# A change to a kernel

A Trainium2 kernel in Tile for eight cores. Each change is traced through the code before it is run; then its result is given, and at the end why.

## The reference

~~~python
import jax, jax.numpy as jnp
from jax import lax
import numpy as np
D_MODEL = 1024
BATCH = 1
SEQ = 1024
DEPTH = 1
CHUNK = 64
HEAD_DIM = 64
N_HEADS_SB = 8
N_HEADS_FOX = 8
D_SB = N_HEADS_SB * HEAD_DIM
D_FOX = N_HEADS_FOX * HEAD_DIM
D_FF = 4 * D_MODEL
Q_BLOCK = 128
N_IN = 3 * D_SB + 3 * D_FOX + N_HEADS_FOX
N_MOD = 6
EPS = 1e-6
kernel_name = "hybrid_stickbreak_forgetting_adaln_block"
def rmsnorm(x, g):
    xf = x.astype(jnp.float32)
    y = xf * lax.rsqrt(jnp.mean(xf * xf, axis=-1, keepdims=True) + EPS)
    return (y * g.astype(jnp.float32)).astype(x.dtype)
def modulate(h, shift, scale):
    return h * (1.0 + scale[:, None, :]) + shift[:, None, :]
def to_heads(t, n_heads):
    b, s, _ = t.shape
    return t.reshape(b, s, n_heads, HEAD_DIM).transpose(0, 2, 1, 3)
def to_query_blocks(t):
    b, h, s, d = t.shape
    return t.reshape(b, h, s // Q_BLOCK, Q_BLOCK, d).transpose(2, 0, 1, 3, 4)
def from_query_blocks(o):
    nblk, b, h, qb, d = o.shape
    return o.transpose(1, 0, 3, 2, 4).reshape(b, nblk * qb, h * d)
def stick_breaking_attention(q, k, v):
    s_len = q.shape[2]
    scale = HEAD_DIM ** -0.5
    kf = k.astype(jnp.float32)
    vf = v.astype(jnp.float32)
    key_pos = jnp.arange(s_len)
    def block(args):
        qb, i = args
        q_pos = i * Q_BLOCK + jnp.arange(Q_BLOCK)
        z = jnp.einsum('bhqd,bhkd->bhqk', qb.astype(jnp.float32), kf) * scale
        valid = key_pos[None, :] < q_pos[:, None]
        log_1m_beta = jnp.where(valid, jax.nn.log_sigmoid(-z), 0.0)
        suffix = lax.cumsum(log_1m_beta, axis=3, reverse=True) - log_1m_beta
        w = jnp.where(valid, jnp.exp(jax.nn.log_sigmoid(z) + suffix), 0.0)
        return jnp.einsum('bhqk,bhkd->bhqd', w, vf)
    out = lax.map(block, (to_query_blocks(q), jnp.arange(s_len // Q_BLOCK)))
    return from_query_blocks(out)
def forgetting_attention(q, k, v, log_f):
    b, h, s_len, _ = q.shape
    scale = HEAD_DIM ** -0.5
    kf = k.astype(jnp.float32)
    vf = v.astype(jnp.float32)
    F = jnp.cumsum(log_f.astype(jnp.float32), axis=-1)
    F_blocks = F.reshape(b, h, s_len // Q_BLOCK, Q_BLOCK).transpose(2, 0, 1, 3)
    key_pos = jnp.arange(s_len)
    def block(args):
        qb, Fq, i = args
        q_pos = i * Q_BLOCK + jnp.arange(Q_BLOCK)
        z = jnp.einsum('bhqd,bhkd->bhqk', qb.astype(jnp.float32), kf) * scale
        z = z + Fq[..., :, None] - F[:, :, None, :]
        valid = key_pos[None, :] <= q_pos[:, None]
        p = jax.nn.softmax(jnp.where(valid, z, -jnp.inf), axis=-1)
        return jnp.einsum('bhqk,bhkd->bhqd', p, vf)
    out = lax.map(block, (to_query_blocks(q), F_blocks, jnp.arange(s_len // Q_BLOCK)))
    return from_query_blocks(out)
def setup_float32(seed: int = 0) -> dict:
    key = jax.random.key(0)
    ks = jax.random.split(key, 20)
    f32 = jnp.float32
    nrm = lambda k, shape, s: (jax.random.normal(k, shape, f32) * s)
    D = D_MODEL
    return {
        "x": nrm(ks[0], (BATCH, SEQ, D), 1.0),
        "c": nrm(ks[1], (BATCH, D), 1.0),
        "w_ada": nrm(ks[2], (DEPTH, D, N_MOD * D), 0.2 * D ** -0.5),
        "b_ada": nrm(ks[3], (DEPTH, N_MOD * D), 0.02),
        "g_mix": 1.0 + nrm(ks[4], (DEPTH, D), 0.02),
        "w_in": nrm(ks[5], (DEPTH, D, N_IN), D ** -0.5),
        "b_f": 3.0 + nrm(ks[6], (DEPTH, N_HEADS_FOX), 0.5),
        "w_gate": nrm(ks[7], (DEPTH, D, 2 * D), D ** -0.5),
        "b_gate": nrm(ks[8], (DEPTH, 2 * D), 0.02),
        "w_out_sb": nrm(ks[9], (DEPTH, D_SB, D), D_SB ** -0.5),
        "w_out_fox": nrm(ks[10], (DEPTH, D_FOX, D), D_FOX ** -0.5),
        "w_o": nrm(ks[11], (DEPTH, D, D), D ** -0.5),
        "g_mlp": 1.0 + nrm(ks[12], (DEPTH, D), 0.02),
        "w_ff1": nrm(ks[13], (DEPTH, D, D_FF), D ** -0.5),
        "b_ff1": nrm(ks[14], (DEPTH, D_FF), 0.02),
        "w_ff2": nrm(ks[15], (DEPTH, D_FF, D), D_FF ** -0.5),
        "b_ff2": nrm(ks[16], (DEPTH, D), 0.02),
        "g_final": 1.0 + nrm(ks[17], (D,), 0.02),
    }
def reference_float32(x, c, w_ada, b_ada, g_mix, w_in, b_f, w_gate, b_gate, w_out_sb, w_out_fox,
              w_o, g_mlp, w_ff1, b_ff1, w_ff2, b_ff2, g_final):
    o_qkv_sb = 3 * D_SB
    o_qkv_fox = o_qkv_sb + 3 * D_FOX
    for layer in range(DEPTH):
        mod = c @ w_ada[layer] + b_ada[layer]
        sh1, sc1, gt1, sh2, sc2, gt2 = jnp.split(mod, N_MOD, axis=-1)
        h = modulate(rmsnorm(x, g_mix[layer]), sh1, sc1)
        proj = h @ w_in[layer]
        q_sb, k_sb, v_sb = jnp.split(proj[..., :o_qkv_sb], 3, axis=-1)
        q_fx, k_fx, v_fx = jnp.split(proj[..., o_qkv_sb:o_qkv_fox], 3, axis=-1)
        log_f = jax.nn.log_sigmoid(proj[..., o_qkv_fox:].astype(jnp.float32)
                                   + b_f[layer]).transpose(0, 2, 1)
        o_sb = stick_breaking_attention(to_heads(q_sb, N_HEADS_SB), to_heads(k_sb, N_HEADS_SB),
                                        to_heads(v_sb, N_HEADS_SB)).astype(x.dtype)
        o_fx = forgetting_attention(to_heads(q_fx, N_HEADS_FOX), to_heads(k_fx, N_HEADS_FOX),
                                    to_heads(v_fx, N_HEADS_FOX), log_f).astype(x.dtype)
        gates = jax.nn.sigmoid(h @ w_gate[layer] + b_gate[layer])
        g_sb, g_fx = jnp.split(gates, 2, axis=-1)
        merged = g_sb * (o_sb @ w_out_sb[layer]) + g_fx * (o_fx @ w_out_fox[layer])
        x = x + gt1[:, None, :] * (merged @ w_o[layer])
        h = modulate(rmsnorm(x, g_mlp[layer]), sh2, sc2)
        u = jnp.square(jax.nn.relu(h @ w_ff1[layer] + b_ff1[layer]))
        x = x + gt2[:, None, :] * (u @ w_ff2[layer] + b_ff2[layer])
    return rmsnorm(x, g_final)
_drawn_inputs = setup_float32
def setup_float32(seed=0):
    import zlib
    import numpy as np
    out = dict(_drawn_inputs(seed))
    spreads = {}
    factors = {'g_mix': 8.0,
     'b_f': 5.929,
     'b_gate': 21.994,
     'g_mlp': 8.0,
     'b_ff1': 8.0,
     'b_ff2': 200.0,
     'g_final': 24.266}
    for name, (base, spread) in spreads.items():
        noise = np.random.default_rng([zlib.crc32(name.encode()), seed]).standard_normal(out[name].shape)
        drawn = base * np.exp(spread * noise) if base else spread * noise
        out[name] = __import__('jax').numpy.asarray(drawn.astype(out[name].dtype))
    for name, factor in factors.items():
        out[name] = (out[name] * factor).astype(out[name].dtype)
    return out
def setup_inputs():
    return {k: jnp.asarray(v).astype(jnp.bfloat16) for k, v in setup_float32(0).items()}
def reference(**inputs):
    out = reference_float32(**{k: v.astype(jnp.float32) for k, v in inputs.items()})
    return jax.tree.map(lambda v: v.astype(jnp.bfloat16), out)
~~~

## The kernel

This version passes the check below.

~~~python
import concourse.bass as bass
from concourse import mybir
from concourse.libnrt import PhysicalAddress, get_dma_mask_from_physical, logical_to_physical_core_id
ALL = ("core_a", "core_b", "hbm")
BF = mybir.dt.bfloat16
F32 = mybir.dt.float32
HF = mybir.dt.float16
ACT = mybir.ActivationFunctionType
OP = mybir.AluOpType
AX = mybir.AxisListType
NEG = -1.0e30
EPS = 1e-6
ASC = 64.0
def input_shard_spec():
    return {
        "x": (None, ALL, None),
        "c": (None, ALL),
        "w_ada": (None, ALL, None),
        "b_f": (None, ALL),
    }
def kernel(tc, ins, outs):
    from contextlib import ExitStack
    nc = tc.nc
    rg = [list(range(8))]
    pid = nc.sync.partition_id()
    V, S, G, T = nc.vector, nc.scalar, nc.gpsimd, nc.tensor
    nosync = mybir.DependencyInfo(mybir.DependencyClass.NoSync, mybir.DependencyReason.DATA)
    sync = mybir.DependencyInfo(mybir.DependencyClass.Sync, mybir.DependencyReason.DATA)
    def after(later, earlier):
        for a in later:
            for b in earlier:
                tc.add_manual_dep(a.ins, b.ins.name, nosync, reason="order")
    ctx = ExitStack()
    with ctx:
        cst = ctx.enter_context(tc.sbuf_pool(name="cst", bufs=1))
        wk = ctx.enter_context(tc.sbuf_pool(name="wk", bufs=3))
        wp = ctx.enter_context(tc.sbuf_pool(name="wp", bufs=19))
        ps = ctx.enter_context(tc.psum_pool(name="ps", bufs=8))
        def psb(dt=F32, name="pt"):
            return ps.tile([128, 512 if dt == F32 else 1024], dt, name=name, tag="ps")
        def gather(out, in_):
            with tc.collective(replica_groups=rg, shared_outs=[out], sems=1) as cc:
                inc = cc.remote_dma_broadcast_einops(out, in_, remote_sem=cc.sems[0], repeat="R p f -> S p R f")
                cc.wait_inc(cc.sems[0], inc, acquire=[out])
        xs = cst.tile([128, 1024], BF, name="xs")
        wada = cst.tile([128, 6144], BF, name="wada", tag="B12")
        cvec = cst.tile([128, 1], BF, name="cvec")
        vrA = cst.tile([56, 128], BF, name="vrA")
        vrB = cst.tile([42, 128], BF, name="vrB")
        def vrow(t, r, nm, n, eng):
            return eng.dma_start(out=t[r:r + n, :], in_=ins[nm][0].rearrange("(a p) -> a p", p=128))
        warm = cst.tile([128, 1], F32, name="warm")
        V.memset(warm[:], 0.0)
        S.activation(warm[:], warm[:], ACT.Sqrt)
        nc.sync.dma_start(out=xs[:], in_=ins["x"][0])
        nc.scalar.dma_start(out=wada[:, 1024:2048], in_=ins["w_ada"][0, :, 1024:2048])
        vrow(vrA, 8, "b_ada", 48, nc.scalar)
        vrow(vrA, 0, "g_mix", 8, nc.scalar)
        nc.scalar.dma_start(out=cvec[:], in_=ins["c"].rearrange("a p -> p a"))
        win = cst.tile([128, 8, 385], BF, name="win", tag="C6")
        wsrc = ins["w_in"][0].rearrange("(a p) n -> p a n", p=128)
        def win_load(slot, t):
            if slot == 6:
                return nc.sync.dma_start(out=win[:, :, 384:385], in_=wsrc[:, :, bass.ds(pid + 3072, 1)])
            return nc.sync.dma_start(out=win[:, :, slot * 64:slot * 64 + 64], in_=wsrc[:, :, bass.ds(pid * 64 + t * 512, 64)])
        for slot, t in ((0, 0), (1, 3), (2, 1), (3, 4)):
            win_load(slot, t)
        zer = cst.tile([128, 512], HF, name="zer")
        V.memset(zer[:], 0.0)
        def tri(name, dt, fill, pattern, cm, op, inv):
            t = cst.tile([128, 128], dt, name=name)
            V.memset(t[:], inv)
            G.affine_select(out=t[:], in_=t[:], pattern=[[pattern, 128]], compare_op=op, fill=fill, base=0, channel_multiplier=cm)
            return t
        ident = tri("ident", BF, 1.0, 1, -1, OP.not_equal, 0.0)
        identh = tri("identh", HF, 1.0, 1, -1, OP.not_equal, 0.0)
        triS = tri("triS", BF, 0.0, -1, 1, OP.is_gt, -1.0)
        triC = tri("triC", BF, 0.0, 1, -1, OP.is_ge, -1.0)
        cumF = tri("cumF", F32, 0.0, 1, -1, OP.is_ge, 1.0)
        mk_qk = tri("mk_qk", BF, NEG, -1, 1, OP.is_ge, 0.0)
        mk_kq = tri("mk_kq", BF, NEG, 1, -1, OP.is_ge, 0.0)
        bmask = cst.tile([24, 8], F32, name="bmask")
        V.memset(bmask[:], 1.0)
        G.affine_select(out=bmask[:], in_=bmask[:], pattern=[[-3, 8]], compare_op=OP.is_ge, fill=0.0, base=0, channel_multiplier=1)
        G.affine_select(out=bmask[:], in_=bmask[:], pattern=[[3, 8]], compare_op=OP.is_ge, fill=0.0, base=2, channel_multiplier=-1)
        def keep_warm(n, behind=None):
            p = psb()
            for _ in range(n):
                m = T.matmul(p[:], zer[:, 0:128], zer[:], start=True, stop=True)
                if behind:
                    after([m], [behind])
            return m
        kw = keep_warm(8)
        vp = psb(BF)
        vt = T.transpose(vp[:, 0:56], vrA[:], ident[0:56, 0:56])
        after([vt], [kw])
        vcA = cst.tile([128, 56], F32, name="vcA")
        V.tensor_scalar(vcA[:, 8:56], vp[:, 8:56], 0.125, None, OP.mult)
        V.tensor_scalar(vcA[:, 16:24], vcA[:, 16:24], 0.125, None, OP.add)
        V.tensor_copy(vcA[:, 0:8], vp[:, 0:8])
        V.tensor_scalar(vcA[:, 40:48], vcA[:, 40:48], 0.125, None, OP.add)
        gmixc = vcA[:, 0:8]
        badac = vcA[:, 8:56]
        parts = {}
        def ada_part(lo, hi, nm, behind=None):
            n = hi - lo
            p = psb()
            for t in range(lo, hi):
                m = T.matmul(p[:, t - lo:t - lo + 1], wada[:, t * 128:t * 128 + 128], cvec[:], start=True, stop=True)
                if behind:
                    after([m], [behind])
            part = cst.tile([128, n], F32, name="adp" + nm)
            parts[nm] = V.tensor_tensor(part[:], p[:, 0:n], badac[:, lo:hi], OP.add)
            return part
        def ada_sum(gat, n, nm):
            res = cst.tile([128, n], F32, name="adr" + nm)
            V.tensor_reduce(res[:], gat[:].rearrange("p r c -> p c r"), AX.X, OP.add)
            return res
        sq = cst.tile([128, 1024], F32, name="sq", tag="LT")
        ssx = cst.tile([128, 2], F32, name="ssx")
        rx = cst.tile([128, 1], F32, name="rx")
        S.activation(sq[:, 0:512], xs[:, 0:512], ACT.Square, accum_out=ssx[:, 0:1])
        V.scalar_tensor_tensor(sq[:, 512:1024], xs[:, 512:1024], 1.0, xs[:, 512:1024], OP.mult, OP.mult, accum_out=ssx[:, 1:2])
        V.tensor_scalar(ssx[:, 1:2], ssx[:, 1:2], 1.0 / 1024, EPS, OP.mult, OP.add)
        rxs = S.activation(rx[:], ssx[:, 0:1], ACT.Sqrt, bias=ssx[:, 1:2], scale=1.0 / 1024)
        V.reciprocal(rx[:], rx[:])
        dgx = cst.tile([128, 128], HF, name="dgx")
        dgx_op = V.tensor_scalar(dgx[:], identh[:], rx[:], None, OP.mult)
        part_sc = ada_part(8, 16, "sc")
        hall = [cst.tile([128, 8, 4, 128], HF, name=f"hall{g}", tag=f"A8{g}") for g in range(2)]
        hown = [cst.tile([128, 2, 128], HF, name=f"hown{g}") for g in range(4)]
        hcp = []
        for g in range(4):
            hp = psb()
            for j in range(2):
                kk = g * 2 + j
                T.matmul(hp[:, j * 128:j * 128 + 128], xs[:, kk * 128:kk * 128 + 128], dgx[:], start=True, stop=True)
            hcp.append((S.copy if g % 2 else V.tensor_copy)(hown[g][:].rearrange("p a b -> p (a b)"), hp[:, 0:256]))
        softw = S.activation(warm[:], warm[:], ACT.Softplus)
        after([softw], hcp)
        tc.add_manual_dep(nc.sync.dma_start(out=wada[:, 0:1024], in_=ins["w_ada"][0, :, 0:1024]).ins, hcp[0].ins.name, sync, reason="gate")
        keep_warm(7)
        gsc = cst.tile([128, 8, 8], F32, name="gsc")
        gsh = cst.tile([128, 8, 8], F32, name="gsh")
        hq = [hall[g // 2][:, :, g % 2 * 2:g % 2 * 2 + 2, :] for g in range(4)]
        ctx1 = ExitStack()
        cc = ctx1.enter_context(tc.collective(replica_groups=rg, shared_outs=[gsc[:], hall[0][:], hall[1][:], gsh[:]], sems=6))
        isc = cc.remote_dma_broadcast_einops(gsc[:], part_sc[:], remote_sem=cc.sems[4], repeat="R p f -> S p R f")
        incs = [cc.remote_dma_broadcast_einops(hq[g], hown[g][:], remote_sem=cc.sems[g], repeat="R p k f -> S p R k f") for g in range(4)]
        cc.wait_inc(cc.sems[4], isc, acquire=[gsc[:]])
        A1 = cst.tile([128, 8], F32, name="A1")
        V.tensor_tensor(A1[:], ada_sum(gsc, 8, "sc")[:], gmixc, OP.mult)
        wqk = wp.tile([128, 8, 256], HF, name="wqk", tag="w")
        wv = cst.tile([128, 8, 129], HF, name="wv", tag="I4")
        for k in range(8):
            last_hv = V.tensor_scalar(wqk[:, k, :], win[:, k, 0:256], A1[:, k:k + 1], None, OP.mult)
        for a in ((4, 2), (5, 5), (6, 0)):
            tc.add_manual_dep(win_load(*a).ins, last_hv.ins.name, sync, reason="gate")
        cc.wait_inc(cc.sems[0], incs[0], acquire=[hq[0]])
        cc.wait_inc(cc.sems[1], incs[1], acquire=[hq[1]])
        def hx(k):
            return hall[k // 4][:, :, k % 4, :]
        pv = [psb() for _ in range(3)]
        pq = [psb() for _ in range(2)]
        pk = [psb() for _ in range(2)]
        def proj_qk(g, w):
            for h in range(2):
                for k in range(g * 2, g * 2 + 2):
                    m = T.matmul((pq, pk)[w][h][:], wqk[:, k, w * 128:w * 128 + 128], hx(k)[:, h * 4:h * 4 + 4, :], start=(k == 0), stop=(k == 7))
            return m
        for g in range(2):
            proj_qk(g, 0)
            mm1 = proj_qk(g, 1)
        cc.wait_inc(cc.sems[2], incs[2], acquire=[hq[2]])
        part_sh = ada_part(0, 8, "sh", mm1)
        proj_qk(2, 0)
        proj_qk(2, 1)
        ish = cc.remote_dma_broadcast_einops(gsh[:], part_sh[:], remote_sem=cc.sems[5], repeat="R p f -> S p R f")
        cc.wait_inc(cc.sems[3], incs[3], acquire=[hq[3]])
        cc.wait_inc(cc.sems[5], ish, acquire=[gsh[:]])
        ctx1.close()
        B1 = ada_sum(gsh, 8, "sh")
        B1h = cst.tile([128, 8], HF, name="B1h")
        V.tensor_copy(B1h[:], B1[:])
        gt1 = cst.tile([1, 1], HF, name="gt1")
        gate_h = parts["sh"]
        def gated(d, g):
            tc.add_manual_dep(d.ins, g.ins.name, sync, reason="gate")
            return d
        chain = []
        def load(dst, src, g=None, last=True):
            d = gated(nc.sync.dma_start(out=dst, in_=src), g or gate_h)
            if len(chain) >= 3:
                gated(d, chain[-3])
            if last:
                chain.append(d)
            return d
        def stream(shape, srcs, name, g=None):
            t = wp.tile(shape, BF, name=name, tag="w")
            pieces = srcs(t)
            for i, (dst, src) in enumerate(pieces):
                load(dst, src, g, i == len(pieces) - 1)
            return t
        def kcols(nm, k0, nk, c0, ncol, g=None):
            src = ins[nm][0].rearrange("(a p) n -> p a n", p=128)[:, k0:k0 + nk, c0:c0 + ncol]
            return stream([128, nk, ncol], lambda t: [(t[:], src)], f"{nm}_{k0}_{c0}", g)
        for r, nm, n in ((0, "g_mlp", 8), (8, "b_ff1", 32)):
            gated(vrow(vrB, r, nm, n, nc.sync), gate_h)
        gated(nc.sync.dma_start(out=vrB[40:42, :], in_=ins["b_gate"][0].rearrange("(a p) -> a p", p=128)[bass.ds(pid * 2, 2), :]), gate_h)
        bfb = cst.tile([128, 1], BF, name="bfb")
        load(bfb[:], ins["b_f"][0:1, :].to_broadcast([128, 1]))
        wg = wp.tile([128, 8, 256], BF, name="wg", tag="w")
        load(wg[:], ins["w_gate"][0].rearrange("(a p) n -> p a n", p=128)[:, :, bass.ds(pid * 256, 256)])
        load(wada[:, 2048:6144], ins["w_ada"][0, :, 2048:6144])
        wout = []
        for i in range(4):
            cs = slice(i * 256, i * 256 + 256)
            wout.append(stream([128, 8, 256], lambda t: [
                (t[0:64], ins["w_out_sb"][0].rearrange("(r d) n -> d r n", d=64)[:, :, cs]),
                (t[64:128], ins["w_out_fox"][0].rearrange("(r d) n -> d r n", d=64)[:, :, cs])], f"wout{i}"))
        wo = [kcols("w_o", 0, 8, i * 256, 256) for i in range(4)]
        b2b = cst.tile([128, 1024], BF, name="b2b")
        load(b2b[:], ins["b_ff2"][0:1, :].to_broadcast([128, 1024]))
        gfb = cst.tile([128, 1024], BF, name="gfb")
        load(gfb[:], ins["g_final"][:].unsqueeze(0).to_broadcast([128, 1024]))
        w1 = [kcols("w_ff1", 0, 8, i * 256, 256) for i in range(8)]
        ms = []
        ones = cst.tile([128, 128], BF, name="ones")
        ms.append(V.memset(ones[:], 1.0))
        onesh = cst.tile([128, 128], HF, name="onesh")
        ms.append(V.memset(onesh[:], 1.0))
        onesf = cst.tile([128, 128], F32, name="onesf")
        ms.append(V.memset(onesf[:], 1.0))
        qs = cst.tile([128, 1024], HF, name="qs", tag="E2")
        KS = cst.tile([128, 1024], HF, name="KS", tag="H2")
        qf = cst.tile([128, 1024], HF, name="qf", tag="F2")
        kf = cst.tile([128, 1024], HF, name="kf", tag="G2")
        ms.append(V.memset(qf[96:128, :], 0.0))
        ms.append(V.memset(qf[64:96, :], ASC))
        ms.append(V.memset(kf[64:96, :], 0.0))
        ms.append(V.memset(kf[96:128, :], ASC))
        vf = cst.tile([128, 8, 65], HF, name="vf")
        ms.append(V.memset(vf[:], 1.0))
        zero8 = cst.tile([128, 8], F32, name="zero8")
        ms.append(V.memset(zero8[:], 0.0))
        after(ms, [last_hv])
        vs = cst.tile([128, 8, 64], HF, name="vs")
        fraw = cst.tile([128, 8], F32, name="fraw")
        bff = cst.tile([128, 1], F32, name="bff")
        ge = cst.tile([128, 8], F32, name="ge")
        ph_sig, ph_sp, ph_exp = [], [], []
        wvo = V.tensor_tensor(wv[:, 0:4, :], win[:, 0:4, 256:385], A1[:, 0:4].unsqueeze(2).to_broadcast([128, 4, 129]), OP.mult)
        after([wvo], [parts["sh"]])
        for k in range(4, 8):
            S.activation(wv[:, k, :], win[:, k, 256:385], ACT.Copy, scale=A1[:, k:k + 1])
        proj_qk(3, 0)
        hs = [slice(h * 512, h * 512 + 512) for h in range(2)]
        proj_qk(3, 1)
        pbq = psb()
        for w in range(2):
            for k in range(8):
                T.matmul(pbq[:, w:w + 1], win[:, k, w * 128:w * 128 + 128], B1h[:, k:k + 1], start=(w == 0 and k == 0), stop=(k == 7), skip_group_check=True)
        bqk = cst.tile([128, 2], F32, name="bqk")
        V.tensor_scalar(bqk[:, 0:1], pbq[:, 0:1], 0.125, None, OP.mult)
        V.tensor_copy(bqk[:, 1:2], pbq[:, 1:2])
        bq, bk = bqk[:, 0:1], bqk[:, 1:2]
        for h in range(2):
            V.tensor_scalar(qs[:, hs[h]], pq[h][:], 0.125, bq, OP.mult, OP.add)
        for h in range(2):
            S.activation(KS[:, hs[h]], pk[h][:], ACT.Identity, bias=bk)
        for src, dst in ((qs, qf), (KS, kf)):
            V.tensor_copy(dst[0:64, :], src[64:128, :])
            V.tensor_copy(src[64:128, :], src[0:64, :])
        pbv = psb()
        for k in range(8):
            T.matmul(pbv[:, 0:129], B1h[:, k:k + 1].to_broadcast([128, 128]), win[:, k, 256:385], start=(k == 0), stop=(k == 7))
        bv = cst.tile([128, 129], F32, name="bv")
        V.tensor_copy(bv[:], pbv[:, 0:129])
        off, tot = [], 0
        for i in range(8):
            off.append(tot)
            tot += (8 - i) * 128
        beta = cst.tile([128, tot], HF, name="beta", tag="BT")
        Lt = cst.tile([128, tot], BF, name="Lt", tag="LT")
        def sb_prep(dst, func, ph):
            for pair in (((1, 0), (0, 0)), ((1, 1), (1, 2)), ((1, 3), (1, 4)), ((0, 1), (1, 5)), ((0, 2), (1, 6)), ((0, 3), (1, 7))):
                todo = []
                lone = ph is ph_sp and pair[0] in ((1, 0), (1, 1))
                for half, (h, i) in enumerate(pair):
                    q0 = max(i, 4 * h) * 128
                    q1 = (4 * h + 4) * 128
                    n = q1 - q0
                    z = psb()
                    r = slice(0, 64) if lone else slice(half * 64, half * 64 + 64)
                    T.matmul(z[:, 0:n], KS[r, i * 128:i * 128 + 128], qs[r, q0:q1], start=True, stop=True)
                    todo.append((z, n, off[i] + q0 - i * 128, i >= 4 * h))
                for z, n, o, diag in todo:
                    ph.append(S.activation(dst[:, o:o + n], z[:, 0:n], func))
                    if diag:
                        G.affine_select(out=dst[:, o:o + 128], in_=dst[:, o:o + 128], pattern=[[1, 128]], compare_op=OP.is_gt, fill=0.0, base=0, channel_multiplier=-1)
                yield
        pvv = [pv[b][:, 0:(3, 3, 2)[b] * 129].rearrange("p (j d) -> p j d", d=129) for b in range(3)]
        pvs = [slice(b * 3, min(b * 3 + 3, 8)) for b in range(3)]
        V.tensor_tensor(bff[:], bfb[:], bv[:, 128:129], OP.add)
        def v_out(b):
            n = (3, 3, 2)[b]
            for d, c in ((vs[:, pvs[b], :], 0), (vf[:, pvs[b], 0:64], 64)):
                V.tensor_tensor(d, pvv[b][:, :, c:c + 64], bv[:, c:c + 64].unsqueeze(1).to_broadcast([128, n, 64]), OP.add)
        def proj_v():
            for i in range(8):
                for k in range(8):
                    T.matmul(pv[i // 3][:, (i % 3) * 129:(i % 3) * 129 + 129], hx(k)[:, i, :], wv[:, k, :],
                             start=(k == 0 and i % 3 == 0), stop=(k == 7), skip_group_check=True)
                if i in (2, 5, 7):
                    b = i // 3
                    V.tensor_scalar(fraw[:, pvs[b]], pvv[b][:, :, 128], bff[:], -1.0, OP.add, OP.mult)
                    if i < 7:
                        v_out(b)
                yield
        pvg = proj_v()
        for _ in range(3):
            next(pvg)
        spg = sb_prep(Lt, ACT.Softplus, ph_sp)
        wgS = wp.tile([128, 8, 256], HF, name="wgS", tag="w")
        wgo = []
        next(spg)
        for r in range(4):
            next(spg)
            next(pvg)
            for k in range(r * 2, r * 2 + 2):
                wgo.append(V.tensor_scalar(wgS[:, k, :], wg[:, k, :], A1[:, k:k + 1], None, OP.mult))
        next(pvg)
        next(pvg, None)
        vpb = psb(BF)
        T.transpose(vpb[:, 0:42], vrB[:], ident[0:42, 0:42])
        vcB = cst.tile([128, 42], F32, name="vcB")
        after([V.tensor_copy(vcB[:], vpb[:, 0:42])], wgo)
        gmlpc, b1c, bgc = vcB[:, 0:8], vcB[:, 8:40], vcB[:, 40:42]
        hb = cst.tile([128, 2], F32, name="hb")
        pbg = psb()
        for j in range(2):
            for k in range(8):
                T.matmul(pbg[:, j:j + 1], wg[:, k, j * 128:j * 128 + 128], B1h[:, k:k + 1], start=(j == 0 and k == 0), stop=(k == 7), skip_group_check=True)
        V.tensor_tensor(hb[:], bgc, pbg[:, 0:2], OP.add)
        V.tensor_scalar(hb[:], hb[:], 0.5, None, OP.mult)
        w1 += [kcols("w_ff1", 0, 8, i * 256, 256) for i in range(8, 10)]
        ph_sp.append(S.activation(ge[:], fraw[:], ACT.Softplus))
        next(spg)
        next(spg, None)
        gi = cst.tile([128, 8], F32, name="gi")
        V.tensor_tensor_scan(gi[:], ge[:], zero8[:], 0.0, OP.add, OP.add)
        V.tensor_tensor(gi[:], gi[:], ge[:], OP.subtract)
        v_out(2)
        tg = cst.tile([128, 2, 8, 128], HF, name="tg")
        tgs = cst.tile([128, 2, 8, 128], HF, name="tgs")
        tail = []
        def gates():
            for j in range(2):
                for h in range(2):
                    p = psb()
                    for k in range(8):
                        after([T.matmul(p[:], wgS[:, k, j * 128:j * 128 + 128], hx(k)[:, h * 4:h * 4 + 4, :], start=(k == 0), stop=(k == 7))], tail)
                        if k % 2 and k < 7:
                            yield
                    yield
                    ph_exp.append(S.activation(tgs[:, j, h * 4:h * 4 + 4, :], p[:].rearrange("p (r s) -> p r s", s=128), ACT.Tanh, scale=0.5, bias=hb[:, j:j + 1]))
        gatb = cst.tile([128, 8, 32], F32, name="gatb")
        orecv = cst.tile([128, 8, 128], HF, name="orecv")
        ctx2 = ExitStack()
        cc = ctx2.enter_context(tc.collective(replica_groups=rg, shared_outs=[gatb[:], tg[:, 0], orecv[:], tg[:, 1]], sems=4))
        partb = ada_part(16, 48, "b")
        inc = cc.remote_dma_broadcast_einops(gatb[:], partb[:], remote_sem=cc.sems[0], repeat="R p f -> S p R f")
        cc.wait_inc(cc.sems[0], inc, acquire=[gatb[:]])
        btg = sb_prep(beta, ACT.Sigmoid, ph_sig)
        gg = gates()
        next(btg)
        next(btg)
        next(gg)
        p = psb()
        T.matmul(p[:, 0:8], cumF[:], ge[:], start=True, stop=False)
        T.matmul(p[:, 0:8], onesf[:], gi[:], start=False, stop=True)
        def split3(src, n, nm):
            sp = cst.tile([128, n, 3], HF, name=nm)
            ra = cst.tile([128, n], F32, name=nm + "a")
            rb = cst.tile([128, n], F32, name=nm + "b")
            V.tensor_copy(sp[:, :, 0], src)
            V.tensor_tensor(ra[:], src, sp[:, :, 0], OP.subtract)
            V.tensor_copy(sp[:, :, 1], ra[:])
            V.tensor_tensor(rb[:], ra[:], sp[:, :, 1], OP.subtract)
            V.tensor_copy(sp[:, :, 2], rb[:])
            return sp
        def split_rows(dst, sp, mask):
            n = sp.shape[1]
            p = psb()
            T.matmul(p[0:n, 0:128], sp, identh[:], start=True, stop=True)
            V.tensor_tensor(dst.rearrange("p (j s) -> p j s", s=128), p[0:n, 0:128].unsqueeze(1).to_broadcast([n, 8, 128]),
                            mask.unsqueeze(2).to_broadcast([n, 8, 128]), OP.mult)
        nF = cst.tile([128, 8], F32, name="nF")
        V.tensor_scalar(nF[:], p[:, 0:8], 1.0 / ASC, None, OP.mult)
        fsp = split3(nF[:], 8, "fsp")
        ocat = cst.tile([128, 8, 128], HF, name="ocat", tag="I2")
        nm = cst.tile([128, 8], F32, name="nm")
        nmh = cst.tile([128, 8], HF, name="nmh")
        nm2 = cst.tile([128, 8, 2], F32, name="nm2")
        V.memset(nm2[:, 0:4, 1], NEG)
        def fox_max():
            for jb in range(7, -1, -1):
                c, j = jb // 4, jb % 4
                for h in range(c + 1):
                    n = 512 if h < c else (j + 1) * 128
                    p = psb()
                    T.matmul(p[:, 0:n], qf[:, jb * 128:jb * 128 + 128], kf[:, h * 512:h * 512 + n], start=True, stop=(h < c))
                    if h == c:
                        T.matmul(p[:, j * 128:j * 128 + 128], ident[:], mk_qk[:], start=False, stop=True)
                    V.tensor_reduce(nm2[:, jb, h:h + 1], p[:, 0:n], AX.X, OP.max)
                    yield
        def fox_m():
            V.tensor_tensor(nm[:], nm2[:, :, 0], nm2[:, :, 1], OP.max)
            V.tensor_scalar(nmh[:], nm[:], -1.0 / ASC, None, OP.mult)
        def fox_s(c, i):
            q0 = max(i, 4 * c) * 128
            q1 = (4 * c + 4) * 128
            n = q1 - q0
            diag = i >= 4 * c
            p = psb()
            T.matmul(p[:, 0:n], kf[:, i * 128:i * 128 + 128], qf[:, q0:q1], start=True, stop=not diag)
            if diag:
                T.matmul(p[:, 0:128], ident[:], mk_kq[:], start=False, stop=True)
            w = wk.tile([128, 512], HF, name="pf", tag="pf", bufs=6)
            ph_exp.append(S.activation(w[:, 0:n], p[:, 0:n], ACT.Exp))
            return w
        def fox_av(c, i, O, w):
            q0 = max(i, 4 * c) * 128
            n = (4 * c + 4) * 128 - q0
            for j in range(n // 128):
                jb = q0 // 128 + j
                T.matmul(O[:, (jb - 4 * c) * 65:(jb - 4 * c) * 65 + 65], w[:, j * 128:j * 128 + 128], vf[:, i, :],
                         start=(i == 4 * c + 3), stop=(i == 0), skip_group_check=True)
        def fox_done(c, O):
            rs = cst.tile([128, 4], F32, name=f"rs{c}")
            Ov = O[:, 0:260].rearrange("p (j d) -> p j d", d=65)
            V.reciprocal(rs[:], Ov[:, :, 64])
            V.tensor_tensor(ocat[:, 4 * c:4 * c + 4, 64:128], Ov[:, :, 0:64], rs[:].unsqueeze(2).to_broadcast([128, 4, 64]), OP.mult)
        def sb_geo(c, i):
            q0 = max(i, 2 * c) * 128
            n = (2 * c + 2) * 128 - q0
            return q0 // 128, n, 256 - n, off[i] + q0 - i * 128
        def sb_p(c, i, P):
            jb, n, a, o = sb_geo(c, i)
            if i < 2 * c + 1:
                _, n1, a1, o1 = sb_geo(c, i + 1)
                T.matmul(P[:, a1:256], triC[:], Lt[:, o1:o1 + n1], start=False, stop=False, skip_group_check=True)
            T.matmul(P[:, a:256], triS[:], Lt[:, o:o + n], start=(i == 2 * c + 1), stop=False, skip_group_check=True)
            w = wk.tile([128, 256], HF, name="ws", tag="ws", bufs=8)
            ph_exp.append(S.activation(w[:, 0:n], P[:, a:256], ACT.Exp))
            V.tensor_tensor(w[:, 0:n], w[:, 0:n], beta[:, o:o + n], OP.mult)
            return w
        def sb_av(c, i, O, w):
            jb, n, a, o = sb_geo(c, i)
            for j in range(n // 128):
                T.matmul(O[:, (jb + j) * 64:(jb + j) * 64 + 64], w[:, j * 128:j * 128 + 128], vs[:, i, :],
                         start=False, stop=False, skip_group_check=True)
        def run(*gens):
            gens = list(gens)
            while gens:
                for g in list(gens):
                    if next(g, gens) is gens:
                        gens.remove(g)
        from itertools import chain as seq
        next(gg)
        next(btg)
        next(gg)
        split_rows(kf[64:88, :], fsp[:].rearrange("p j c -> p (j c)"), bmask[:])
        next(btg)
        mx = fox_max()
        for st in (mx, mx, gg, btg, mx, mx, gg, btg, mx, mx, mx, mx):
            next(st)
        Os = psb()
        T.matmul(Os[:], identh[:], zer[:], start=True, stop=False, skip_group_check=True)
        P = [psb() for _ in range(4)]
        Of = {}
        fx = [(0, i) for i in range(3, -1, -1)] + [(1, i) for i in range(7, -1, -1)]
        todo = [[(c, i) for i in range(2 * c + 1, -1, -1)] for c in range(4)]
        osend = cst.tile([128, 8, 128], HF, name="osend", tag="D2")
        def to_send(b, n):
            otp = psb(HF)
            for j in range(n):
                tr = T.transpose(otp[:, j * 128:j * 128 + 128], ocat[:, b + j, :], identh[:])
            if b == 6:
                tail.append(tr)
            return V.tensor_copy(osend[:, b:b + n, :].rearrange("p a b -> p (a b)"), otp[:, 0:n * 128])
        def sb_done(b, n, eng):
            return eng(ocat[:, b:b + n, 0:64], Os[:, b * 64:(b + n) * 64].rearrange("p (j d) -> p j d", d=64))
        pend = []
        for rnd in range(9):
            new = []
            for c in (3, 2, 1, 0):
                if todo[c]:
                    i = todo[c].pop(0)[1]
                    new.append((sb_av, (c, i, Os, sb_p(c, i, P[c]))))
            if rnd < 2:
                next(mx)
                next(mx)
            if rnd == 1:
                next(mx, None)
                fox_m()
            if rnd == 2:
                split_rows(qf[96:104, :], nmh[:], ident[0:8, 0:8])
            for _ in range((0, 0, 2, 3, 3, 3, 1, 0, 0)[rnd]):
                c, i = fx.pop(0)
                if c not in Of:
                    Of[c] = psb()
                new.append((fox_av, (c, i, Of[c], fox_s(c, i))))
            for _ in range((2, 2, 1, 1, 1, 1, 0, 0, 0)[rnd]):
                next(gg, None)
            if rnd == 4:
                inc = cc.remote_dma_broadcast_einops(tg[:, 0], tgs[:, 0], remote_sem=cc.sems[1], rearrange="R p S f -> S p R f")
                cc.wait_inc(cc.sems[1], inc, acquire=[tg[:, 0]])
            for f, a in pend:
                f(*a)
                if f is fox_av and a[1] == 0:
                    fox_done(a[0], a[2])
            pend = new
            if rnd == 5:
                sb_done(0, 4, V.tensor_copy)
            if rnd == 6:
                sb_done(4, 2, V.tensor_copy)
                to_send(0, 4)
            if rnd == 7:
                xTp = psb(BF)
                for k in range(8):
                    T.transpose(xTp[:, k * 128:k * 128 + 128], xs[:, k * 128:k * 128 + 128], ident[:])
                to_send(4, 2)
        ph_exp.append(sb_done(6, 2, S.copy))
        sent = to_send(6, 2)
        mod2 = cst.tile([128, 32], F32, name="mod2")
        after([V.tensor_reduce(mod2[:], gatb[:].rearrange("p r c -> p c r"), AX.X, OP.add)], [sent])
        B2, GT2 = mod2[:, 8:16], mod2[:, 24:32]
        GT1 = cst.tile([128, 8], F32, name="GT1")
        V.tensor_scalar(GT1[:], mod2[:, 0:8], 0.5, None, OP.mult)
        A2 = cst.tile([128, 8], F32, name="A2")
        V.tensor_tensor(A2[:], mod2[:, 16:24], gmlpc, OP.mult)
        after(ph_sig, ph_sp)
        after(ph_exp, ph_sig)
        inc = cc.remote_dma_broadcast_einops(orecv[:], osend[:], remote_sem=cc.sems[2], rearrange="R p S f -> S p R f")
        cc.wait_inc(cc.sems[2], inc, acquire=[orecv[:]])
        for _ in gg:
            pass
        inc = cc.remote_dma_broadcast_einops(tg[:, 1], tgs[:, 1], remote_sem=cc.sems[3], rearrange="R p S f -> S p R f")
        cc.wait_inc(cc.sems[3], inc, acquire=[tg[:, 1]])
        ctx2.close()
        go = V.tensor_copy(gt1[:], orecv[0:1, 0, 0:1])
        w1 += [kcols("w_ff1", 0, 8, i * 256, 256, go) for i in range(10, 16)]
        w2 = [[kcols("w_ff2", f * 4, 4, h * 512, 512, go) for f in range(8)] for h in range(2)]
        sqw = S.activation(warm[:], warm[:], ACT.Sqrt)
        after([sqw], ph_exp)
        GA = cst.tile([128, 8], F32, name="GA")
        V.tensor_tensor(GA[:], GT1[:], A2[:], OP.mult)
        xT = cst.tile([128, 8, 128], BF, name="xT")
        after([V.tensor_copy(xT[:].rearrange("p a b -> p (a b)"), xTp[:])], [sent])
        xTA = cst.tile([128, 8, 128], HF, name="xTA")
        for n in range(8):
            V.tensor_scalar(xTA[:, n, :], xT[:, n, :], A2[:, n:n + 1], None, OP.mult)
        mT = cst.tile([128, 8, 128], HF, name="mT", tag="F2")
        x2T = cst.tile([128, 8, 128], HF, name="x2T", tag="C6")
        sqT = cst.tile([128, 8, 128], BF, name="sqT", tag="H2")
        x2A = cst.tile([128, 8, 129], HF, name="x2A", tag="G2")
        pw = [psb(), psb()]
        def wo_mm(k, n):
            T.matmul(pw[n // 4][:, (n % 4) * 128:(n % 4) * 128 + 128], wo[n // 2][:, k, (n % 2) * 128:(n % 2) * 128 + 128], mT[:, k, :],
                     start=(k == 0 and n % 4 == 0), stop=(k == 7), skip_group_check=True)
        pab = [[psb(), psb()] for _ in range(2)]
        mTv = mT[:].rearrange("p (g j) s -> p j g s", j=2)
        for j in range(2):
            for G2 in range(2):
                for g in range(G2 * 2, G2 * 2 + 2):
                    c0 = (g % 2 * 2 + j) * 128
                    js = slice(j * 128, j * 128 + 128)
                    for r in range(8):
                        for kind in range(2):
                            rows = slice(kind * 64, kind * 64 + 64)
                            T.matmul(pab[G2][kind][:, c0:c0 + 128], wout[g][rows, r, js], orecv[rows, r, :],
                                     start=(r == 0 and c0 == 0), stop=(r == 7), skip_group_check=True)
                m = []
                for kind in range(2):
                    mm = wk.tile([128, 2, 128], F32, name=f"m{kind}", tag=f"m{kind}", bufs=2)
                    V.scalar_tensor_tensor(mm[:], tg[:, j, kind * 4 + G2 * 2:kind * 4 + G2 * 2 + 2, :], 1.0,
                                           pab[G2][kind][:].rearrange("p (g j s) -> p j g s", j=2, s=128)[:, j], OP.add, OP.mult)
                    m.append(mm)
                V.tensor_tensor(mTv[:, j, G2 * 2:G2 * 2 + 2, :], m[0][:], m[1][:], OP.add)
        first, last = (0, 2, 4, 6, 1, 3), (5, 7)
        for k in first:
            for n in range(8):
                wo_mm(k, n)
        for n in range(8):
            for k in last:
                wo_mm(k, n)
        for n in range(8):
            V.scalar_tensor_tensor(x2A[:, n, 0:128], pw[n // 4][:, (n % 4) * 128:(n % 4) * 128 + 128], GA[:, n:n + 1], xTA[:, n, :], OP.mult, OP.add)
        V.tensor_copy(x2A[:, :, 128], B2)
        for n in range(8):
            V.scalar_tensor_tensor(x2T[:, n, :], pw[n // 4][:, (n % 4) * 128:(n % 4) * 128 + 128], GT1[:, n:n + 1], xT[:, n, :], OP.mult, OP.add)
            if n % 4 == 3:
                S.activation(sqT[:, n - 3:n + 1, :], x2T[:, n - 3:n + 1, :], ACT.Square)
        r2 = cst.tile([128, 128], F32, name="r2")
        def rms2():
            sp2 = psb()
            for k in range(8):
                T.matmul(sp2[:, 0:128], ones[:], sqT[:, k, :], start=(k == 0), stop=(k == 7))
            epst = cst.tile([128, 1], F32, name="epst")
            G.memset(epst[:], EPS)
            S.activation(r2[:], sp2[:, 0:128], ACT.Sqrt, bias=epst[:], scale=1.0 / 1024)
            V.reciprocal(r2[:], r2[:])
        uT = cst.tile([128, 32, 128], BF, name="uT", tag="B12")
        t2 = cst.tile([128, 1024], F32, name="t2", tag="LT")
        def ff1(p, j, f, k, start):
            T.matmul(p[:, j * 129:j * 129 + 129], w1[f // 2][:, k, (f % 2) * 128:(f % 2) * 128 + 128], x2A[:, k, :], start=start, stop=(k == 7), skip_group_check=True)
        p01 = [psb(), psb()]
        for k in range(8):
            for f in range(6):
                ff1(p01[f // 3], f % 3, f, k, k == 0 and f % 3 == 0)
        rms2()
        for g in range(11):
            fs = list(range(g * 3, min(g * 3 + 3, 32)))
            nf = len(fs)
            if g < 2:
                p = p01[g]
            else:
                p = psb()
                for j, f in enumerate(fs):
                    for k in range(8):
                        ff1(p, j, f, k, k == 0 and j == 0)
            pv3 = p[:, 0:nf * 129].rearrange("p (j d) -> p j d", d=129)
            cb = wk.tile([128, 3], F32, name="cb", tag="cb")
            V.tensor_tensor(cb[:, 0:nf], pv3[:, :, 128], b1c[:, fs[0]:fs[0] + nf], OP.add)
            ur = wk.tile([128, 3, 128], F32, name="ur", tag="ur", bufs=2)
            V.tensor_tensor(ur[:, 0:nf, :], pv3[:, :, 0:128], r2[:].unsqueeze(1).to_broadcast([128, nf, 128]), OP.mult)
            uh = wk.tile([128, 3, 128], HF, name="uh", tag="uh", bufs=2)
            for j in range(nf):
                S.activation(uh[:, j, :], ur[:, j, :], ACT.Relu, bias=cb[:, j:j + 1])
            V.tensor_tensor(uT[:, fs[0]:fs[0] + nf, :], uh[:, 0:nf, :], uh[:, 0:nf, :], OP.mult)
            if g in (5, 7):
                h = (g - 5) // 2
                sl = slice(h * 512, h * 512 + 512)
                p = psb(HF)
                for k in range(4):
                    T.transpose(p[:, k * 128:k * 128 + 128], x2T[:, h * 4 + k, :], identh[:])
                V.tensor_tensor(t2[:, sl], t2[:, sl], p[:, 0:512], OP.add)
            if g == 3:
                gt2b = cst.tile([128, 1024], F32, name="gt2b")
                for h in range(2):
                    dg = wk.tile([128, 4, 128], HF, name="dg", tag="big", bufs=2)
                    for k in range(4):
                        dgo = G.tensor_scalar(dg[:, k, :], identh[:], GT2[:, h * 4 + k:h * 4 + k + 1], None, OP.mult)
                        after([dgo], [go])
                    p = psb()
                    T.matmul(p[:], onesh[:], dg[:].rearrange("p a b -> p (a b)"), start=True, stop=True)
                    V.tensor_copy(gt2b[:, h * 512:h * 512 + 512], p[:])
                t2op = G.tensor_tensor(t2[:], gt2b[:], b2b[:], OP.mult)
                after([t2op], [go])
        fall = [cst.tile([128, 8, 512], BF, name=f"fall{h}", tag=f"A8{h}") for h in range(2)]
        for h in range(2):
            after([G.memset(fall[h][:], 0.0)], [t2op])
        x3 = cst.tile([128, 1024], F32, name="x3", tag="BT")
        ss3 = cst.tile([128, 3], F32, name="ss3")
        xg = cst.tile([128, 1024], F32, name="xg", tag="I4")
        srt = cst.tile([128, 1], F32, name="srt")
        for i, (c0, c1) in enumerate(((0, 512), (512, 896), (896, 1024))):
            y = psb()
            n, h = c1 - c0, c0 // 512
            for f in range(32):
                T.matmul(y[:, 0:n], uT[:, f, :], w2[h][f // 4][:, f % 4, c0 - 512 * h:c1 - 512 * h], start=(f == 0), stop=(f == 31))
            sl = slice(c0, c1)
            V.tensor_tensor(x3[:, sl], y[:, 0:n], gt2b[:, sl], OP.mult)
            V.tensor_tensor(x3[:, sl], x3[:, sl], t2[:, sl], OP.add)
            sq3 = wk.tile([128, 512], F32, name="sq3", tag="big", bufs=2)
            S.activation(sq3[:, 0:n], x3[:, sl], ACT.Square, accum_out=ss3[:, i:i + 1])
            (G if i < 2 else V).tensor_tensor(xg[:, sl], x3[:, sl], gfb[:, sl], OP.mult)
            if i == 1:
                V.tensor_tensor(srt[:], ss3[:, 0:1], ss3[:, 1:2], OP.add)
                V.tensor_scalar(srt[:], srt[:], 1.0 / 1024, EPS, OP.mult, OP.add)
        r3 = cst.tile([128, 1], F32, name="r3")
        S.activation(r3[:], ss3[:, 2:3], ACT.Sqrt, bias=srt[:], scale=1.0 / 1024)
        V.reciprocal(r3[:], r3[:])
        fin = [cst.tile([128, 512], BF, name=f"fin{h}") for h in range(2)]
        fp = [fin[q // 2][:, q % 2 * 256:q % 2 * 256 + 256] for q in range(4)]
        for q in range(4):
            sl = slice(q * 256, q * 256 + 256)
            if q % 2:
                S.activation(fp[q], xg[:, sl], ACT.Copy, scale=r3[:])
            else:
                V.tensor_scalar(fp[q], xg[:, sl], r3[:], None, OP.mult)
        phys_of = [[logical_to_physical_core_id(lg, node, trn_type="TRN2") for lg in range(128)] for node in range(4)]
        narms = 128 if phys_of[0] == phys_of[1] else 512
        fq = [fall[q // 2][:, :, q % 2 * 256:q % 2 * 256 + 256] for q in range(4)]
        ranks = ((1, 4), (4, 8))
        parts8 = [fq[q][:, a:b, :] for q in range(4) for a, b in ranks]
        with tc.collective(replica_groups=rg, shared_outs=parts8, sems=8) as cc:
            for arm in tc.SwitchCoreId([mybir.EngineType.Pool], n=narms):
                phys = phys_of[arm.node_id_4]
                rank = arm.logical % 8
                first = arm.logical - rank
                root = phys[first]
                if rank:
                    pa = PhysicalAddress.from_phys(root, node_id=arm.node_id_4)
                    mask = get_dma_mask_from_physical(phys[arm.logical], root)
                    for q in range(4):
                        cc.remote_dma(fq[q][:, rank, :], fp[q], remote_sem=cc.sems[2 * q + rank // 4], pid=pa.pnc, routing_id=pa.rid, dma_engine_mask=mask)
                else:
                    cc.wait_entry_barrier(synchronizes=parts8)
                    def inc(r0, r1):
                        return sum(bin(get_dma_mask_from_physical(phys[first + r], root)).count("1") for r in range(r0, r1))
                    for n in range(8):
                        cc.wait_inc(cc.sems[n], inc(*ranks[n % 2]), acquire=[parts8[n]])
        ov = outs[0][0].rearrange("(r p) f -> p r f", p=128)
        for h in range(2):
            nc.scalar.dma_start(out=ov[:, 0, h * 512:h * 512 + 512], in_=fin[h][:])
        for n in range(8):
            a, b = ranks[n % 2]
            nc.sync.dma_start(out=ov[:, a:b, n // 2 * 256:n // 2 * 256 + 256], in_=parts8[n])
~~~

## The check

Each version is built for the chip and then run in the instruction-level simulator with its race detector on. The run must end, and the outputs must be finite and agree with the reference within bounds. A version can fail by a data race, a semaphore race, a deadlock, NaN or inf, wrong values, a read of memory that it has not written, or a refusal by the build. The simulator fills memory that was never written with NaN and refuses most reads of bytes that still belong to an earlier tile. Tile gives a tile its slot at its first write; tiles of one tag take their slots in the order in which the code first writes them, while other ready work may be reordered; a deadlock over slots is found when the kernel is built. The race detector takes semaphore waits and drains, with what follows from them, as order. Queue order serves between TensorE's matmuls and transposes, except in the row-tile case below; on another engine it does not order a compute instruction's write after an earlier compute instruction's read, whatever the distance. It also counts as data races, when nothing orders them, two engines on one PSUM bank and 32-partition quadrant, reads included; two matmuls from different row tiles of one tiling mode into one bank and quadrant; and two Pool instructions in which different Q7 cores both read or both write the same 16 partitions, the cores being counted from each operand's start partition. A wait on an engine's compute instruction covers its earlier compute instructions. Most reads of SBUF or PSUM bytes last written under another tensor's name are refused, padding included.

## Change 1, to the kernel above

~~~diff
--- before.py
+++ after.py
@@ -78,7 +78,6 @@
         triC = tri("triC", BF, 0.0, 1, -1, OP.is_ge, -1.0)
         cumF = tri("cumF", F32, 0.0, 1, -1, OP.is_ge, 1.0)
         mk_qk = tri("mk_qk", BF, NEG, -1, 1, OP.is_ge, 0.0)
-        mk_kq = tri("mk_kq", BF, NEG, 1, -1, OP.is_ge, 0.0)
         bmask = cst.tile([24, 8], F32, name="bmask")
         V.memset(bmask[:], 1.0)
         G.affine_select(out=bmask[:], in_=bmask[:], pattern=[[-3, 8]], compare_op=OP.is_ge, fill=0.0, base=0, channel_multiplier=1)
@@ -393,8 +392,9 @@
             n = sp.shape[1]
             p = psb()
             T.matmul(p[0:n, 0:128], sp, identh[:], start=True, stop=True)
-            V.tensor_tensor(dst.rearrange("p (j s) -> p j s", s=128), p[0:n, 0:128].unsqueeze(1).to_broadcast([n, 8, 128]),
-                            mask.unsqueeze(2).to_broadcast([n, 8, 128]), OP.mult)
+            for h in range(2):
+                V.tensor_tensor(dst[:, h * 512:h * 512 + 512].rearrange("p (j s) -> p j s", s=128), p[0:n, 0:128].unsqueeze(1).to_broadcast([n, 4, 128]),
+                                mask[:, h * 4:h * 4 + 4].unsqueeze(2).to_broadcast([n, 4, 128]), OP.mult)
         nF = cst.tile([128, 8], F32, name="nF")
         V.tensor_scalar(nF[:], p[:, 0:8], 1.0 / ASC, None, OP.mult)
         fsp = split3(nF[:], 8, "fsp")
@@ -423,11 +423,11 @@
             n = q1 - q0
             diag = i >= 4 * c
             p = psb()
-            T.matmul(p[:, 0:n], kf[:, i * 128:i * 128 + 128], qf[:, q0:q1], start=True, stop=not diag)
-            if diag:
-                T.matmul(p[:, 0:128], ident[:], mk_kq[:], start=False, stop=True)
+            T.matmul(p[:, 0:n], kf[:, i * 128:i * 128 + 128], qf[:, q0:q1], start=True, stop=True)
             w = wk.tile([128, 512], HF, name="pf", tag="pf", bufs=6)
             ph_exp.append(S.activation(w[:, 0:n], p[:, 0:n], ACT.Exp))
+            if diag:
+                G.affine_select(out=w[:, 0:128], in_=w[:, 0:128], pattern=[[1, 128]], compare_op=OP.is_ge, fill=0.0, base=0, channel_multiplier=-1)
             return w
         def fox_av(c, i, O, w):
             q0 = max(i, 4 * c) * 128
@@ -619,6 +619,9 @@
         for k in range(8):
             for f in range(6):
                 ff1(p01[f // 3], f % 3, f, k, k == 0 and f % 3 == 0)
+        p2 = psb()
+        for k in range(8):
+            ff1(p2, 0, 6, k, k == 0)
         rms2()
         for g in range(11):
             fs = list(range(g * 3, min(g * 3 + 3, 32)))
@@ -626,8 +629,10 @@
             if g < 2:
                 p = p01[g]
             else:
-                p = psb()
+                p = p2 if g == 2 else psb()
                 for j, f in enumerate(fs):
+                    if f == 6:
+                        continue
                     for k in range(8):
                         ff1(p, j, f, k, k == 0 and j == 0)
             pv3 = p[:, 0:nf * 129].rearrange("p (j d) -> p j d", d=129)
~~~

### Trace

1. The diff, hunk by hunk.
 - `mk_kq`, a [128,128] BF constant in `cst`, is deleted.
 - `split_rows` writes its eight 128-column blocks as two `V.tensor_tensor` calls of four blocks each. It touches `p[0:n, 0:128]` in PSUM, `mask`, and `dst` in `kf` or `qf`.
 - `fox_s` loses the mask matmul into `p[:, 0:128]`. The score matmul always has `stop=True`, and a `G.affine_select` now edits `w[:, 0:128]` after the Exp.
 - A new PSUM tile `p2` (tag "ps") takes the eight `ff1` matmuls of f=6 before `rms2()`.
 - Group g=2 reuses `p2` and skips f=6.

2. Is any use of `mk_kq` left? Its only reader was `T.matmul(p[:, 0:128], ident[:], mk_kq[:], ...)`, which is removed. `fox_max` uses `mk_qk`, which stays. No stale name remains.

3. Does `split_rows` still cover everything? h=0 writes columns 0..511 with `mask[:, 0:4]`, and h=1 writes 512..1023 with `mask[:, 4:8]`.
 For `kf[64:88, :]`, n=24 and `bmask` is [24,8]. For `qf[96:104, :]`, n=8 and the mask is `ident[0:8,0:8]`. Both slices give [n,4,128] on all operands.
 Each call has one PSUM tensor input (the broadcast `p`) and one SBUF input, which keeps the VectorE limit of one PSUM tensor input. The values are those of the single call.

4. Does the new select keep the right triangle? `w` has keys on partitions and queries on the free axis. For a diagonal block `q0 = max(i, 4*c)*128 = i*128`, so columns 0..127 are that block's own queries.
 The pattern +1 with `channel_multiplier=-1` and `is_ge` keeps query − key ≥ 0, the same set `mk_kq` left at 0. fx begins (0,3): q0=384, n=128. Later (0,0) has q0=0, n=512. (1,4) has q0=512, n=512, and (1,3) is not diagonal. The geometry is right.
 The operand is SBUF fp16 on Pool, so no PSUM access arises. All 128 partitions are selected in place, each core on its own 16.

5. Is the select ordered against its neighbours? Exp writes `w`, Pool reads and rewrites it, and `fox_av` reads it one round later through `pend`. All three touch the same tile, so Tile's dependency tracking adds the semaphores.
 The tag "pf" has 6 slots and at most three new tiles a round. A slot frees after its `fox_av`, which needs the Exp and, on a diagonal tile, the select. No cycle over slots appears.
 Pool also carries collective work. The round-4 exchange of `tgs[:, 0]` depends on gate matmuls and Tanh, not on a later select, and the `osend` transmission follows the selects by data. No circular wait shows.

6. Which values does the Exp now see above the diagonal? Formerly −1e30 was added there first, so Exp gave 0. Now `S.activation(w[:, 0:n], p[:, 0:n], ACT.Exp)` reads the raw score less the row maximum.
 That maximum comes from `fox_max`, which still adds `mk_qk`: for query q it covers keys ≤ q only. An excluded key is therefore not bounded by it, and the exponent may be positive.

7. How large can it become? `g_mix` is multiplied by 8, so after normalisation h has entries near 8. `w_in` is scaled by D^-0.5, so entries of q and k have a spread near 8.
 A dot product over 64 dimensions then spreads sqrt(64)·8·8 = 512, and times 0.125 it is about 64. The forget term only adds to it: `kf` carries −F, which does not fall as the key index rises, so a key after the query gets a non-negative extra relative to the query's own F.

8. Worked by rows. In block (0,0), query 0 subtracts only z(0,0). The largest of 127 excluded scores is near 2.5·64 = 160, so an excess of 100 or more is ordinary. Above about 88, Exp overflows even fp32.
 `w` is `HF`, whose largest finite value is 65504, so any exponent above about 11.1 is already too large for it.
 For the first tile, (0,3), queries 384..511 have 385 to 512 valid keys and up to 127 excluded ones. Roughly one row in eight has an excluded key above its maximum, typically by about 64/3.5 = 18. Several rows a head therefore pass 11.1 in that tile.
 Block (0,0) makes overflow practically sure on all eight cores.

9. Does the select remove it in time? It replaces the elements by 0.0 instead of multiplying them, so an inf would not become NaN in `fox_av`, and `vf` and `rs` would see clean numbers. The final output alone would come out finite and correct.
 However, the Exp instruction has already written inf into `w` before Pool touches it. The check lists NaN and inf as failures, and nothing in the code clamps the score. The older pattern in `sb_prep`, which selects after Softplus or Sigmoid, differs: those functions stay finite for scores of a few hundred.

10. Does `p2` hold? First writes in "ps" run `p01[0]`, `p01[1]`, `p2`, then `sp2`: four live banks of eight once `pw` and `pab` are consumed.
 f=6 reads `w1[3]`, columns 0..127 of that tile, which is among the eight early loads, and `x2A`, already written. Its k=0 has start=True and clears the whole bank's bits.
 At g=2, fs=[6,7,8]; j=1 and j=2 never satisfy `j == 0`, so they overwrite clear bits at columns 129..386 and then accumulate. j=0 is skipped and its sum stays. The last group, g=10, has fs=[30,31] and is unaffected.

11. Weighing. The `p2`, `split_rows` and `mk_kq` edits close. The remaining fault is numeric: masking moved behind an Exp whose unmasked argument is positive by tens to hundreds, stored in fp16. It is met at the first diagonal `fox_s` tiles whatever the schedule.
 The only doubt is whether an inf that a select later erases counts; if it does not, the outputs would agree. The forecast is a failure by inf on the way.

Verdict before the run: it produces NaN or inf (chance of passing: 20 in 100).

### Result

The version produced NaN or inf.

~~~text
concourse.bass_interp.WorkerFailure: Worker process crashed during simulation: 1 (exit code 1), 2 (exit code 1), 3 (exit code 1), 5 (exit code 1), 6 (exit code 1), 8 (exit code 1)
Worker 1 raised bass_rust.NonfiniteError: pf_836 has 10 nonfinite elements, 0.06103515625%
(The other workers' errors are in this exception's `raised`, and on stderr.)
~~~

## Trying a fix

Steps 6 to 9 found it. `pf_836` is a `pf` tile of `fox_s`; 10 elements at 0.06103515625% make 16384, or 128 by 128, the size of the `w[:, 0:128]` that the select reads. A repair can bound the diagonal scores before `ACT.Exp` and leave the erasing to `G.affine_select`.

~~~diff
--- before.py
+++ after.py
@@ -425,4 +425,6 @@
             p = psb()
             T.matmul(p[:, 0:n], kf[:, i * 128:i * 128 + 128], qf[:, q0:q1], start=True, stop=True)
+            if diag:
+                V.tensor_scalar(p[:, 0:128], p[:, 0:128], 10.0, None, OP.min)
             w = wk.tile([128, 512], HF, name="pf", tag="pf", bufs=6)
             ph_exp.append(S.activation(w[:, 0:n], p[:, 0:n], ACT.Exp))
~~~

Exp of at most 10 is about 22026, below 65504, so no excluded element is inf, and the select then writes 0.0 over it. Valid scores lie near or below 0 after the maximum is subtracted, so the clamp leaves them alone. Columns from 128 on hold valid keys only. The Vector step uses the same PSUM tile between matmul and Exp, is ordered by Tile and takes no slot. The remaining risk is a fault in `p2` that this one hid. Chance of passing: 88 in 100.

The patched version passed the check.

The pass confirms that a bound before `ACT.Exp` removes the inf and that `p2`, `split_rows` and the select after the Exp run beside it; it tested none of these alone, and the patched version was not run on a chip. The patch cures the fault and gives up no part of the change. It adds a Vector pass over PSUM on the eight diagonal tiles. A mask added to `p[:, 0:128]` before the Exp is another place to mend.

## Why change 1 failed

The rule comes from the message: a nonfinite element in an intermediate tile that the select reads fails the run, although it is later overwritten. Before the change, `mk_kq` and its matmul put −1e30 on the excluded scores, so their exponential was 0.

On a chip only the checker objects, as far as the printed code shows: the select fills with 0.0 before `fox_av` reads `w` (not run).

The trace in hindsight. Step 8 decided it, with steps 6 and 7 supplying the missing bound and the size of the scores. Recounted, its numbers hold: ln 65504 is about 11.1, and a row with 385 to 512 valid keys has on average about 64 of 512 excluded, one in eight. The few elements reported fit its "several rows".

The overflow "on all eight cores" is an estimate; the message names six workers, and block (0,0) is not named. The doubt left in step 11, whether an inf later erased counts, is settled: it does. The select, `p2` and `split_rows` edits stay in the patched version, which bears out steps 3, 4, 5 and 10 in the simulator.

To carry over. When a causal mask moves from before an Exp to after it, check whether the subtracted row maximum covers the excluded keys and whether the output dtype holds the unmasked exponential; this checker refuses an inf even where a later select overwrites it.
